# A change to a kernel

A Trainium2 kernel in Tile. Each change is traced through the code before it is run; then its result is given, and at the end why.

## The inputs

From the reference program:

~~~python
D_MODEL = 1024
BATCH = 1
SEQ = 512
DEPTH = 2
N_MEM = 256
NORM_EPS = 1e-6
NEG_INF = -1e30
ATTN_BLOCK = 128
LRU_WIDTH = 1024
LRU_BLOCKS = 16
LRU_BLOCK_DIM = LRU_WIDTH // LRU_BLOCKS
CONV_WIDTH = 4
LRU_C = 8.0
LRU_A_MIN = 0.9
LRU_A_MAX = 0.999
DIL_GROUPS = ((128, 1), (512, 4), (2048, 16))
DIL_HEADS = 4
DIL_HEAD_DIM = 128
DIL_WIDTH = DIL_HEADS * DIL_HEAD_DIM
DIL_QKV = len(DIL_GROUPS) * DIL_WIDTH
MEM_HEADS = 4
MEM_HEAD_DIM = 64
MEM_WIDTH = MEM_HEADS * MEM_HEAD_DIM
NSA_HEADS = 16
NSA_KV_GROUPS = 2
NSA_HEADS_PER_GROUP = NSA_HEADS // NSA_KV_GROUPS
NSA_HEAD_DIM = 64
NSA_WIDTH = NSA_HEADS * NSA_HEAD_DIM
NSA_KV = NSA_KV_GROUPS * NSA_HEAD_DIM
CMP_BLOCK = 32
CMP_STRIDE = 16
SLC_BLOCK = 64
SLC_TOP_N = 8
WIN_SIZE = 512
PHI_HIDDEN = 256
SEL_FORCE = 1e6
N_EVEN = (DEPTH + 1) // 2
N_ODD = DEPTH // 2
HAWK_IN_SPLITS = (LRU_WIDTH, LRU_WIDTH, DIL_QKV, DIL_QKV, DIL_QKV, DIL_WIDTH, MEM_WIDTH, MEM_WIDTH)
HAWK_IN = sum(HAWK_IN_SPLITS)
MEM_LEN = 256
def setup_inputs(seed=0):
    out = dict(first_inputs(seed))
    for name, value in second_inputs(seed + 1).items():
        if name != "x":
            out[name + "_2"] = value
    return out
def setup_inputs(seed=0):
    import zlib
    import numpy as np
    out = dict(_drawn_inputs(seed))
    spreads = {}
    factors = {'hawk_norm': 5.693,
     'hawk_gate_a_b': 8.0,
     'hawk_gate_x_b': 8.0,
     'hawk_mem_norm': 8.0,
     'nsa_norm': 7.273,
     'nsa_pe_k': 8.0,
     'nsa_pe_v': 2.949,
     'nsa_mem_norm': 8.0,
     'mem_2': 3.609,
     'lambda_q1_2': 4.649,
     'lambda_k1_2': 4.924,
     'lambda_q2_2': 8.0,
     'lambda_k2_2': 6.804,
     'diff_subln_g_2': 38.924,
     'w_mem_kv_2': 3.529,
     'w_br_mem_2': 3.528,
     'router_bias_2': 6.895}
    for name, (base, spread) in spreads.items():
        noise = np.random.default_rng([zlib.crc32(name.encode()), seed]).standard_normal(out[name].shape)
        drawn = base * np.exp(spread * noise) if base else spread * noise
        out[name] = __import__('jax').numpy.asarray(drawn.astype(out[name].dtype))
    for name, factor in factors.items():
        out[name] = (out[name] * factor).astype(out[name].dtype)
    return out
~~~

## The kernel

This version passes the check below. Parts that the changes do not touch are left out, as marked.

~~~python
import math
from contextlib import ExitStack, contextmanager
import concourse.bass as bass
import concourse.tile as tile
from concourse import mybir
from concourse.masks import make_identity
F32 = mybir.dt.float32
F32R = mybir.dt.float32r
BF16 = mybir.dt.bfloat16
I32 = mybir.dt.int32
AF = mybir.ActivationFunctionType
OP = mybir.AluOpType
AX = mybir.AxisListType
PSUM = bass.MemoryType.PSUM
DRAM = bass.MemoryType.DRAM
P = 128
T = 512
D = 1024
# ... lines 19 to 28 left out
ALPHA = 4.0 ** 0.25
N_OV = 7
RAW = 6, 2
ORDER = (0, 2, 1, 2, 0, 2, 2, 1, 2, 0, 2, 1)
SLOTS = (16 + N_OV) * P
T2 = (26, 30, 45, 26)
def slopes(n):
    return [float(2.0 ** (-8.0 * (i + 1) / n)) for i in range(n)]
class K:
    def __init__(self, tc, I, es):
        self.tc, self.nc, self.I = tc, tc.nc, I
        pool = lambda name, bufs=1, **kw: es.enter_context(tc.tile_pool(name=name, bufs=bufs, **kw))
        self.cp = pool("const")
        self.wp = pool("work")
        self.dp = pool("dram", space=DRAM)
        self.n = 0
        self.later = []
    @contextmanager
    def phase(self, name, t2, e=0, r=0, pj=3, ps=2, pt=2, po=1):
        old = getattr(self, "ph", None), getattr(self, "pp", None), getattr(self, "bufs", None)
        self.bufs = {"t2": t2, "e": e, "r": r, "pj": pj, "ps": ps, "pt": pt, "po": po}
        with self.tc.tile_pool(name=name, bufs=1) as self.ph:
            with self.tc.tile_pool(name=name + "p", bufs=1, space=PSUM) as self.pp:
                yield
        self.ph, self.pp, self.bufs = old
    def t2(self, dt=F32, name="t"):
        return self.ph.tile([P, 512], dt, name=name, tag="t2", bufs=self.bufs["t2"])
    def rt(self, name="r", dt=F32):
# ... lines 57 to 62 left out
    def x2(self):
        return [self.t2(F32, "x") for _ in range(2)]
    def small(self, shape, dt=F32, name="s", bufs=3):
        return self.ph.tile([P] + list(shape), dt, name=name, tag=name, bufs=bufs)
    def pj(self, name="pj"):
        return self.pp.tile([P, 512], F32, name=name, tag="pj", bufs=self.bufs["pj"])
    def ps(self, name="ps"):
        return self.pp.tile([P, 512], F32, name=name, tag="ps", bufs=self.bufs["ps"])
    def pt(self, name="pt"):
        return self.pp.tile([P, 512], F32, name=name, tag="pt", bufs=self.bufs["pt"])
    def po(self, name="po"):
        return self.pp.tile([P, 512], F32, name=name, tag="po", bufs=self.bufs["po"])
    def hi(self, out, src, scale=1.0, bias=None):
        if bias is not None or not isinstance(scale, float):
            self.nc.scalar.activation(out, src, AF.Identity, bias=0.0 if bias is None else bias, scale=scale)
        elif scale == 1.0:
            self.nc.scalar.copy(out, src)
        else:
            self.nc.scalar.activation(out, src, AF.Copy, scale=scale)
    def lo(self, out, src, h, scale=1.0):
        if isinstance(scale, float) and scale == 1.0:
            self.nc.vector.tensor_tensor(out, src, h.bitcast(F32), op=OP.subtract)
        else:
            self.nc.vector.scalar_tensor_tensor(out, src, scale, h.bitcast(F32), op0=OP.mult, op1=OP.subtract)
    def split(self, src, scale=1.0, name="y"):
        h, l = self.t2(F32R, name + "h"), self.t2(F32R, name + "l")
        n = src.shape[-1]
        self.hi(h[:, :n], src, scale)
        self.lo(l[:, :n], src, h[:, :n], scale)
        return h, l
    def chunk(self, pieces, kt=4):
        raw = self.wp.tile([P, 4, 256], F32, name="wr", tag="wr", bufs=4)
        wh = self.wp.tile([P, 4, 256], F32R, name="wh", tag="wh", bufs=3)
        wl = self.wp.tile([P, 4, 256], F32R, name="wl", tag="wl", bufs=3)
        c = 0
        for ap in pieces:
            n = ap.shape[1]
            self.nc.sync.dma_start(raw[:, :kt, c:c + n], ap.rearrange("(k p) c -> p k c", p=P))
            c += n
        self.nc.scalar.copy(wh[:, :kt, :c], raw[:, :kt, :c])
        ins = self.nc.vector.tensor_tensor(wl[:, :kt, :c], raw[:, :kt, :c], wh[:, :kt, :c].bitcast(F32), op=OP.subtract)
        if self.later:
            with self.tc.issue_after(ins.ins):
                self.later.pop()()
        return wh, wl
    def wcols(self, W, c0, n=256, k0=0, kt=8):
        out = []
        for k in range(0, kt, 4):
            m = min(4, kt - k)
            r0 = (k0 + k) * P
            ws = W if isinstance(W, list) else [(W, c0, n)]
            h, l = self.chunk([w[r0:r0 + m * P, a:a + b] for w, a, b in ws], m)
            out += [(h[:, i], l[:, i]) for i in range(m)]
        return out
    def mm3(self, ps, a, b, first, last):
        mm = self.nc.tensor.matmul
        mm(ps, a[0], b[0], start=first, stop=False)
        mm(ps, a[0], b[1], start=False, stop=False)
        mm(ps, a[1], b[0], start=False, stop=last)
    def fm(self, w, x, n=512, cols=2):
        for j in range(cols):
            ps = self.pj()
            for k in range(len(w)):
                self.mm3(ps[:, :n], [v[:, j * P:(j + 1) * P] for v in w[k]], [v[:, :n] for v in x[k]],
                         k == 0, k == len(w) - 1)
            yield ps
    def tm(self, w, x, tok, ps):
        n = ps.shape[-1]
        for k in range(len(w)):
            self.mm3(ps, [tok(v) for v in x[k]], [v[:, :n] for v in w[k]], k == 0, k == len(w) - 1)
    def tm2(self, w, x, toks, ps):
        n = ps.shape[-1] // len(toks)
        mm = self.nc.tensor.matmul
        for k in range(len(w)):
            for a, tok in enumerate(toks):
                d = ps[:, a * n:(a + 1) * n]
                end = k == len(w) - 1
                mm(d, tok(x[k][0]), w[k][0][:, :n], start=k == 0 and a == 0, stop=False, skip_group_check=True)
                mm(d, tok(x[k][0]), w[k][1][:, :n], start=False, stop=False, skip_group_check=True)
                mm(d, tok(x[k][1]), w[k][0][:, :n], start=False, stop=end, skip_group_check=True)
    def rsqrt(self, y, v, n):
        nc = self.nc
        t = self.small([16], name="rs")[:, :n]
# ... lines 146 to 155 left out
    def rms(self, x, eps=1e-6):
        nc = self.nc
        s = self.small([5], name="rms")
        out = self.x2()
# ... lines 160 to 162 left out
        nc.vector.tensor_scalar(s[:, 2:3], s[:, 2:3], 1.0 / D, eps, op0=OP.mult, op1=OP.add)
# ... lines 164 to 167 left out
    def features(self, xs, i0, out, g=None, b=None):
        nc = self.nc
        c = slice(i0 * P, (i0 + 2) * P)
        for k in range(0, 8, 2):
            ps = self.pt()
            for u in range(2):
                f = (k + u) % 4 * P
                for a in range(2):
                    nc.tensor.transpose(ps[:, (2 * u + a) * P:(2 * u + a + 1) * P], xs[a][k // 4][:, f:f + P], self.ident)
            for u in range(2):
                if len(out) < 8:
                    out.append(self.xt())
# ... lines 180 to 182 left out
                if b is not None:
                    t = self.t2(F32, "xb")[:, :256]
                    nc.vector.tensor_scalar(t, src, gk, b[:, k + u:k + u + 1], op0=OP.mult, op1=OP.add)
                    self.hi(h, t)
                    self.lo(l, t, h)
                else:
                    self.hi(h, src, gk)
                    self.lo(l, src, h, gk)
    def load_x(self, src, i):
        x = self.x2()
# ... lines 193 to 195 left out
    def constants(self):
        nc, I, cp = self.nc, self.I, self.cp
        self.ident = cp.tile([P, P], F32, name="ident")
        make_identity(nc, self.ident)
# ... lines 200 to 206 left out
        for r in rows:
            src = self.ph.tile([P, P], F32, name=f"vrow{len(self.vec)}")
            n = 0
            for name, a, m in r:
                ap = I[name]
                flat = bass.AP(tensor=ap.tensor, offset=ap.offset + a * P, ap=[[P, m], [1, P]])
# ... lines 213 to 215 left out
            nc.tensor.transpose(ps[:, :n], src[:n], self.ident[:n, :n])
# ... lines 217 to 234 left out
    def mem_x(self, name, gain, halves=None, pair=None):
        nc = self.nc
        def own():
            t = self.t2(F32R, "mx")
            return t[:, :256], t[:, 256:]
        pair = pair or own
        xs = []
        for i in range(2):
            m = (halves or self.x2)()
            for h in range(2):
                nc.sync.dma_start(m[h], self.I[name][0, i * P:(i + 1) * P, h * 512:(h + 1) * 512])
            xs.append(m if gain is None else self.rms(m))
        out = []
        for k in range(8):
            ps = self.pt()
            for i in range(2):
                nc.tensor.transpose(ps[:, i * P:(i + 1) * P], xs[i][k // 4][:, k % 4 * P:(k % 4 + 1) * P], self.ident)
            h, l = pair()
            g = 1.0 if gain is None else gain[:, k:k + 1]
            self.hi(h, ps[:, :256], g)
            self.lo(l, ps[:, :256], h, g)
            out.append((h, l))
        return out
    def mem_kv(self, x, W, hd):
# ... lines 259 to 261 left out
        for c in range(0, kw, 256):
# ... lines 263 to 265 left out
            for j, ps in enumerate(self.fm(w, x, n=256)):
                if hd == 128:
                    self.hi(h[j], ps[:, :256])
                    self.lo(l[j], ps[:, :256], h[j])
# ... lines 270 to 280 left out
        for c in range(0, kw, 256):
            w = self.wcols(W, kw + c)
            ps = self.pj()
            self.tm2(w, x, [lambda v, i=i: v[:, i * P:(i + 1) * P] for i in range(2)], ps)
            for i in range(2):
                nc.scalar.copy(vs[i][:, c:c + 256], ps[:, i * 256:(i + 1) * 256])
        return khs, kls, vs
    def dup(self, ps, hs, ls):
        for a in range(2):
            src = ps[a * 64:(a + 1) * 64]
            for b in range(2):
                self.hi(hs[a][b * 64:(b + 1) * 64], src)
            for b in range(2):
                self.lo(ls[a][b * 64:(b + 1) * 64], src, hs[a][a * 64:(a + 1) * 64])
    def qstack(self, ps, scale, n=512):
        out = []
        for a in range(2):
            q = self.t2(F32R, "q2")
            src = ps[a * 64:(a + 1) * 64, :n]
            hh = q[a * 64:(a + 1) * 64, :n]
            sc = scale[a] if isinstance(scale, list) else scale
            self.hi(hh, src, sc)
            self.lo(q[(1 - a) * 64:(2 - a) * 64, :n], src, hh, sc)
            out.append(q)
        return out
    def scores(self, ps, q, kh, kl, i, n):
        mm = self.nc.tensor.matmul
        c = slice(i * P, (i + 1) * P)
# ... lines 309 to 315 left out
    def softmax_neg(self, e, ps, bias, m, l, scale=1.0):
        nc = self.nc
        nc.vector.tensor_tensor_reduce(out=e, in0=ps, in1=bias, scale=scale, scalar=3e38, op0=OP.add, op1=OP.min,
                                       accum_out=m)
        nc.scalar.activation(e, e, AF.Exp, scale=-1.0, bias=m, accum_out=l)
    def mem_attn(self, q, kv, hd, h, po, half):
# ... lines 322 to 324 left out
        s = self.small([12], name="ms")
# ... lines 326 to 339 left out
        for j in range(2):
            pt = self.pt()
            for i in range(4):
                nc.tensor.transpose(pt[:, i * P:(i + 1) * P], e[:, i * 256 + j * P:i * 256 + (j + 1) * P], self.ident)
            t = self.t2(F32, "pT")
            nc.scalar.copy(t, pt)
            pts.append(t)
        for j in range(2):
            nc.tensor.matmul(po, vs[j][:, h * hd:(h + 1) * hd], pts[j], start=j == 0, stop=j == 1)
    def silu2(self, ps, n=512):
        nc = self.nc
        t = self.t2(F32, "sz")[:, :n]
        nc.scalar.activation(t, ps, AF.Tanh, scale=0.5)
        nc.vector.scalar_tensor_tensor(t, t, 1.0, ps, op0=OP.add, op1=OP.mult)
        return t
    def out_proj(self, y, W, k0, xs):
        nc = self.nc
        for c in range(0, D, 256):
            w = self.wcols(W, c, k0=k0, kt=len(y))
            for i in range(0, 4, 2):
                ps = self.pj()
# ... lines 361 to 382 left out
    def hawk(self, x, after, prep):
        nc, I = self.nc, self.I
        W = I["hawk_w_in"][0]
# ... lines 386 to 412 left out
        xs = [self.load_x(I["x"][0], i) for i in range(4)]
# ... lines 414 to 476 left out
    def dilated(self, W, x, sp, sl, nscale, dx, d1, d2):
        nc = self.nc
        st = [self.small([4, 2, 2], name=f"st{g}") for g in range(3)]
# ... lines 480 to 598 left out
        for ps in self.fm(self.wcols(W, c0), x):
# ... lines 600 to 611 left out
        nc, I = self.nc, self.I
        X = []
        for name, ps in (("nsa_pe_k", psk), ("nsa_pe_v", psv)):
# ... lines 615 to 625 left out
    def compress(self, X, out):
        nc, I = self.nc, self.I
        ph = self.pj()
        w1 = {}
        for c in range(4):
            for b, name in enumerate(("nsa_phi_k_w1", "nsa_phi_v_w1")):
                raw = self.wp.tile([P, 4, 256], F32, name="wr", tag="wr", bufs=4)
# ... lines 633 to 641 left out
        pt = self.pt()
        for k in range(2):
            nc.tensor.transpose(pt[:, k * P:(k + 1) * P], h[:, k * P:(k + 1) * P], self.ident)
        hT = self.t2(F32, "hT")
# ... lines 646 to 665 left out
    def nsa(self, x, src, kv, after, prep):
        nc, I, cp = self.nc, self.I, self.ph
        W = I["nsa_w_in"][0]
# ... lines 669 to 679 left out
        for b, ps in enumerate(self.fm(w, x)):
# ... lines 681 to 691 left out
        ps = next(self.fm(self.wcols(W, 1792, 128), x, cols=1))
        gl = self.t2(F32, "gl")
        nc.vector.tensor_copy(gl[:48], ps[:48])
        pt = self.pt()
# ... lines 696 to 733 left out
        xs = [self.load_x(src, i) for i in range(4)]
# ... lines 735 to 738 left out
        for j, ps in enumerate(self.fm(self.wcols(W, c * 256), x)):
            qs += self.qstack(ps, [-0.125 / sl[c * 4 + 2 * j + a] for a in range(2)])
            yield
        for ps in self.fm(self.wcols(W, 1840 + c * 256), x):
# ... lines 743 to 746 left out
    def nsa_head(self, c, a, q, sz, pair, env, yf):
# ... lines 748 to 756 left out
        st = self.small([2, 2, 4], name="nst")
        es = [self.et("ne") for _ in range(2)]
        for i in range(4):
# ... lines 760 to 762 left out
            lo = 32 if i == 3 else 0
# ... lines 764 to 816 left out
        pt = self.pt()
# ... lines 818 to 826 left out
    def rope_tables(self):
# ... lines 828 to 834 left out
        for j, f in enumerate(INV_FREQ):
# ... lines 836 to 858 left out
        for j, name in enumerate(("lambda_q1_2", "lambda_k1_2", "lambda_q2_2", "lambda_k2_2")):
            ap = self.I[name]
            nc.sync.dma_start(lq[:, j], bass.AP(tensor=ap.tensor, offset=ap.offset, ap=[[0, P], [1, P]]))
# ... lines 862 to 873 left out
    def rope(self, ps, ip, outs):
# ... lines 875 to 877 left out
        a, b = self.t2(F32, "ro"), self.t2(F32, "rp")
# ... lines 879 to 887 left out
        else:
            for i, o in enumerate(outs):
                v = lambda t: t[:, i * 256:(i + 1) * 256].rearrange("p (h d) -> p h d", h=4)[:, :, None, :].to_broadcast([P, 4, 2, 64])
                nc.vector.tensor_tensor(o.rearrange("p (h u d) -> p h u d", h=4, u=2), v(a), v(b), op=OP.add)
    def diff_proj(self, x, W, c, out):
        nc = self.nc
        def tok(w, ip):
            ps = self.pj()
            self.tm2(w, x, [lambda u, i=i: u[:, i * P:(i + 1) * P] for i in (2 * ip, 2 * ip + 1)], ps)
            return ps
        w = self.wcols(W, 1024 + c * 256)
        kr, qr = [], []
        for ip in range(2):
            t = [self.t2(F32, "kr") for _ in range(2)]
            self.rope(tok(w, ip), ip, t)
            kr += t
            yield
        w = self.wcols(W, c * 256)
        for ip in range(2):
            t = self.t2(F32, "qr")
            self.rope(tok(w, ip), ip, [t])
            qr.append(t)
            if ip == 0:
                ks = []
                for hh in range(4):
                    pt = self.pt()
                    for i in range(4):
                        nc.tensor.transpose(pt[:, i * P:(i + 1) * P], kr[i][:, hh * P:(hh + 1) * P], self.ident)
                    ks.append(self.split(pt, 1.0, "k"))
            yield
        w = self.wcols(W, 2048 + c * 256)
        vt, qs = [], []
        for ip in range(2):
            ps = tok(w, ip)
            v = self.t2(F32, "bv")
            nc.scalar.copy(v, ps)
            vt.append(v.rearrange("p (b c) -> p b c", b=2))
            if ip == 0:
                for pair in range(2):
                    pt = self.pt()
                    for i in range(4):
                        nc.tensor.transpose(pt[:, i * P:(i + 1) * P],
                                            qr[i // 2][:, (i % 2) * 256 + pair * P:(i % 2) * 256 + (pair + 1) * P], self.ident)
                    qs += self.qstack(pt, -0.125)
            else:
                out.append((qs, ks, vt))
            yield
    def diff_head(self, l, b, qkv, gs, ya):
# ... lines 936 to 938 left out
        st = self.small([2, 2, 4], name="dst")
        es = [self.et("be") for _ in range(2)]
        for i in range(4):
            n = (i + 1) * P
            m = max(256, n)
            for u in range(2):
# ... lines 945 to 947 left out
                self.softmax_neg(es[u][:, off[i]:off[i] + n], ps[:, :n], self.cm[:, 384 - i * P:384 - i * P + n],
                                 st[:, 0, u, i:i + 1], st[:, 1, u, i:i + 1])
        nc.vector.reciprocal(st[:, 1], st[:, 1])
        nc.vector.tensor_scalar(st[:, 1, 1], st[:, 1, 1], self.nlam[:, l:l + 1], None, op0=OP.mult)
        for i in range(4):
            o = slice(off[i], off[i] + (i + 1) * P)
            nc.vector.tensor_scalar(es[1][:, o], es[1][:, o], st[:, 1, 1, i:i + 1], None, op0=OP.mult)
            nc.vector.scalar_tensor_tensor(es[0][:, o], es[0][:, o], st[:, 1, 0, i:i + 1], es[1][:, o],
                                           op0=OP.mult, op1=OP.add)
        yield
        pts = {}
        for grp in ((0,), (1, 3), (2,)):
            pt = self.pt()
            t = self.t2(F32, "pT")
            o = 0
            for j in grp:
                for i in range(j, 4):
                    nc.tensor.transpose(pt[:, o:o + P], es[0][:, off[i] + j * P:off[i] + (j + 1) * P], self.ident)
                    pts[j, i] = t[:, o:o + P]
                    o += P
            nc.scalar.copy(t[:, :o], pt[:, :o])
# ... lines 969 to 973 left out
        ss = self.small([2, 4], name="ss")
        on = self.t2(F32, "on")
# ... lines 976 to 983 left out
        yield
        pt = self.pt()
        for i in range(4):
            nc.tensor.transpose(pt[:, i * P:(i + 1) * P], on[:, i * P:(i + 1) * P], self.ident)
        t = self.t2(F32, "yt")
        self.hi(t, pt, gs)
        ya.append(t)
    def diff_attn(self, l, x, W, fill):
        gs = self.small([1], name="gs", bufs=1)
# ... lines 993 to 1005 left out
    def conv_branch(self, l, x, W):
# ... lines 1007 to 1009 left out
        for c in range(2):
            us = []
            for ps in self.fm(self.wcols(W, 4096 + c * 256), x):
                u = self.t2(F32, "cu")
                nc.scalar.copy(u, ps)
                us.append(u)
            vs = []
            for j, ps in enumerate(self.fm(self.wcols(W, 3584 + c * 256), x)):
# ... lines 1018 to 1026 left out
                vs.append(v)
            for j, ps in enumerate(self.fm(self.wcols(W, 3072 + c * 256), x)):
                nc.vector.tensor_tensor(vs[j], vs[j], ps, op=OP.mult)
                y.append(self.split(vs[j]))
        return y
    def mem_branch2(self, kv, x, W):
        y = []
        for c in range(2):
            qs = [self.split(ps, float(128 ** -0.5), "q") for ps in self.fm(self.wcols(W, 4608 + c * 256), x)]
            for a in range(2):
                po = self.po()
                self.mem_attn(qs[a], kv, 128, 2 * c + a, po, 0)
                y.append(self.split(po))
        return y
    def gated(self, y, wb, gates, m):
        nc = self.nc
        for c in range(4):
            ts = gates(c)
            for j, ps in enumerate(self.fm(self.wcols(wb, c * 256, kt=len(y)), y)):
                t = ts[j]
                nc.vector.scalar_tensor_tensor(t, t, 1.0, ps, op0=OP.add, op1=OP.mult)
                if len(m) <= 2 * c + j:
                    m.append(t)
                else:
                    nc.vector.tensor_tensor(m[2 * c + j], m[2 * c + j], t, op=OP.add)
    def gates(self, b, c, x, W, ts):
        for ps in self.fm(self.wcols(W, 5120 + b * D + c * 256), x):
            t = self.t2(F32, "gt")
            self.nc.scalar.activation(t, ps, AF.Tanh, scale=0.5)
            ts.append(t)
            yield ts
# ... lines 1058 to 1070 stand in the diff
    def normal(self, r, st, vector=0):
        for h in range(2):
            if vector:
                self.nc.vector.tensor_scalar(r[h], r[h], st[0], st[1], op0=OP.subtract, op1=OP.mult)
            else:
                self.nc.scalar.activation(r[h], r[h], AF.Identity, scale=st[1], bias=st[2])
    def affine(self, out, n, gb, mul, add):
        for h in range(2):
            mul.tensor_tensor(out[h], n[h], gb[0][h], op=OP.mult)
            add.tensor_tensor(out[h], out[h], gb[1][h], op=OP.add)
    def bcast(self, ap, l=0):
        ts = []
        for h in range(2):
            t = self.t2(F32, "bc")
            self.nc.sync.dma_start(t, bass.AP(tensor=ap.tensor, offset=ap.offset + l * D + h * 512, ap=[[0, P], [1, 512]]))
            ts.append(t)
        return ts
    def block(self, l, x, src, kv, finish):
        nc, I = self.nc, self.I
        W = I["w_in_2"][l]
        halves = lambda t: [t[:, :512], t[:, 512:]]
        vec = lambda name: self.vec[name, 0][:, l * 8:(l + 1) * 8]
        with self.phase(f"mix{l}", t2=T2[2], e=4):
# ... lines 1094 to 1100 left out
            ya = [self.split(t) for t in ya]
# ... lines 1102 to 1106 left out
            mg = [self.split(t, 0.5) for t in m]
            gb = [self.bcast(I["ln1_g_2"], l), self.bcast(I["ln1_b_2"], l)]
            xs = [self.load_x(src, i) for i in range(4)]
# ... lines 1110 to 1113 left out
            self.out_pairs(mg, I["w_out_2"][l], 0, xs, ALPHA, lambda i: self.after_mix(l, xs, i, gb, pl, x1))
            rt = self.route(pl)
            kv = self.mem_kv(mx, I["w_mem_kv_2"][1], 128) if l == 0 else None
        with self.phase(f"moe{l}", t2=T2[3], pj=5, ps=0, pt=3, po=0):
            gb = [self.bcast(I["ln2_g_2"], l), self.bcast(I["ln2_b_2"], l)]
            f = self.moe(l, x1, rt)
# ... lines 1120 to 1122 left out
    def after_mix(self, l, xs, i0, gb, pl, x1):
        nc = self.nc
        vec = lambda name: self.vec[name, 0][:, l * 8:(l + 1) * 8]
        st = [self.ln_stats(xs[i0 + a]) for a in range(2)]
        yield
        for a in range(2):
            self.normal(xs[i0 + a], st[a], a)
        yield
        self.logits(xs[i0:i0 + 2], vec("ln1_g_2"), vec("ln1_b_2"), pl, i0)
        yield
        for a in range(2):
            t = self.x2()
            self.affine(t, xs[i0 + a], gb, nc.gpsimd, nc.gpsimd)
            h, lo = [self.wp.tile([P, D], F32R, name="x1", tag="xt", bufs=8) for _ in range(2)]
            for u in range(2):
                o = slice(u * 512, (u + 1) * 512)
                self.hi(h[:, o], t[u])
                self.lo(lo[:, o], t[u], h[:, o])
            x1[i0 + a] = h, lo
    def moe_constants(self):
# ... lines 1143 to 1149 left out
        self.ov = cp.tile([P, N_OV], F32, name="ov")
        nc.gpsimd.iota(self.ov, pattern=[[1, N_OV]], base=0, channel_multiplier=0, allow_small_or_imprecise_dtypes=True)
# ... lines 1152 to 1157 left out
        nc.gpsimd.memset(self.one16, 1.0)
        self.rb = cp.tile([P, 16], F32, name="rb")
        ap = self.I["router_bias_2"]
        nc.sync.dma_start(self.rb, bass.AP(tensor=ap.tensor, offset=ap.offset, ap=[[0, P], [1, 16]]))
        self.wrt = cp.tile([P, 8, 16], F32, name="wrt")
        nc.sync.dma_start(self.wrt, self.I["w_router_2"].rearrange("(k p) e -> p k e", p=P))
        self.yd = self.dp.tile([SLOTS, D], F32, name="yd")
    def clear_slots(self):
# ... lines 1166 to 1172 stand in the diff
        nc = self.nc
        bc = lambda u: u[:, :, None].to_broadcast([P, 4, 16])
        nc.vector.tensor_reduce(mx, v, axis=AX.X, op=OP.max)
        nc.vector.tensor_tensor(t, v, bc(mx), op=OP.is_equal)
        nc.vector.tensor_tensor(t, t, self.rev[:, None, :].to_broadcast([P, 4, 16]), op=OP.mult)
        m2 = self.small([4], name="fm2")
        nc.vector.tensor_reduce(m2, t, axis=AX.X, op=OP.max)
        nc.vector.tensor_tensor(oh, t, bc(m2), op=OP.is_equal)
    def logits(self, n, g, b, pl, i0):
        nc = self.nc
        xr = []
        for k in range(0, 8, 2):
            pt = self.pt()
            for u in range(2):
                for a in range(2):
                    f = (k + u) % 4 * P
                    nc.tensor.transpose(pt[:, (2 * u + a) * P:(2 * u + a + 1) * P], n[a][(k + u) // 4][:, f:f + P], self.ident)
            t = self.t2(F32, "xr")
            for u in range(2):
                if u:
                    nc.scalar.activation(t[:, 256:], pt[:, 256:], AF.Identity, scale=g[:, k + 1:k + 2], bias=b[:, k + 1:k + 2])
                else:
                    nc.vector.tensor_scalar(t[:, :256], pt[:, :256], g[:, k:k + 1], b[:, k:k + 1], op0=OP.mult, op1=OP.add)
            xr.append(t)
# ... lines 1197 to 1201 left out
    def route(self, pl):
        nc = self.nc
        tt = nc.vector.tensor_tensor
        keep = lambda shape, dt, name: self.wp.tile([P] + shape, dt, name=name, tag=name, bufs=1)
        sc, a, oh1, oh2, sm = [self.small([4, 16], name=f"rt{j}", bufs=1) for j in range(5)]
        q = self.small([4, 4], name="rq", bufs=1)
        bc = lambda v: v[:, :, None].to_broadcast([P, 4, 16])
        v4 = lambda t: t.rearrange("p i (g e) -> p i g e", g=4)
        tt(sc, pl[:, :64].rearrange("p (i e) -> p i e", i=4), self.rb[:, None, :].to_broadcast([P, 4, 16]), op=OP.add)
        self.first_max(sc, oh1, a, q[:, 0])
        tt(sc, sc, bc(q[:, 0]), op=OP.subtract)
        nc.scalar.activation(sc, sc, AF.Exp)
        gm = self.small([4, 4], name="rg", bufs=1)
        nc.vector.tensor_reduce(gm, v4(oh1), axis=AX.X, op=OP.max)
        nc.vector.scalar_tensor_tensor(v4(sm), v4(sc), 1.0, gm[:, :, :, None].to_broadcast([P, 4, 4, 4]), op0=OP.add,
                                       op1=OP.mult)
        nc.vector.scalar_tensor_tensor(sm, oh1, -4.0, sm, op0=OP.mult, op1=OP.add)
        self.first_max(sm, oh2, a, q[:, 1])
        sel = self.small([4, 16], BF16, name="rsel", bufs=1)
        tt(sel, oh1, oh2, op=OP.add)
# ... lines 1222 to 1226 left out
        rank = keep([4, 16], F32, "rank")
        p4 = pp[:, :64].rearrange("p (i e) -> p i e", i=4)
        nc.vector.scalar_tensor_tensor(rank, p4, 1.0, sel, op0=OP.add, op1=OP.mult)
        pos = self.small([4, 16], name="rpos", bufs=1)
        nc.vector.tensor_copy(pos, p4)
        pc = self.po()
        for i in range(4):
            nc.tensor.matmul(pc[:, :16], self.ones, sel[:, i], start=i == 0, stop=i == 3)
        cnt = self.small([4, 16], name="rc", bufs=1)
        nc.vector.tensor_copy(cnt[:, 0], pc[:, :16])
        wv = keep([2, 4], F32, "rw")
        tt(a, oh2, sc, op=OP.mult)
# ... lines 1239 to 1244 stand in the diff
        for lim in (256.5, 384.5):
            nc.vector.tensor_scalar(inc, cnt[:, 0], lim, None, op0=OP.is_gt)
            tt(nov, nov, inc, op=OP.add)
        nc.vector.tensor_tensor_scan(out=inc, data0=self.one16, data1=nov, initial=0.0, op0=OP.mult, op1=OP.add)
        tt(bse, inc, nov, op=OP.subtract)
        nc.vector.tensor_scalar(bse, bse, 128.0, 15.0 * 128.0, op0=OP.mult, op1=OP.add)
        tt(bse, bse, self.e128, op=OP.subtract)
        nc.vector.tensor_scalar(a, pos, 127.5, None, op0=OP.is_gt)
        tt(a, a, bse[:, None, :].to_broadcast([P, 4, 16]), op=OP.mult)
        tt(pos, pos, a, op=OP.add)
        tt(pos, pos, self.e128[:, None, :].to_broadcast([P, 4, 16]), op=OP.add)
        slot, slotf = keep([4, 2], I32, "rslot"), keep([2, 4], F32, "rslotf")
        for j, oh in enumerate((oh1, oh2)):
# ... lines 1258 to 1263 stand in the diff
        nc.vector.tensor_reduce(ebf[:, :N_OV], eb, axis=AX.X, op=OP.add)
        nc.vector.tensor_scalar(ebf[:, :N_OV], ebf[:, :N_OV], 15.0, None, op0=OP.min)
# ... lines 1266 to 1272 stand in the diff
            self.n += 1
            if self.n % 5 in (0, 2):
                raw = self.wp.tile([P, 2, 512], F32, name="wr", tag="wr", bufs=4)
            else:
                raw = self.ph.tile([P, 2, 512], F32, name="mr", tag="mr", bufs=RAW[0])
            if self.n % 2:
                wh = self.wp.tile([P, 2, 512], F32R, name="wh", tag="wh", bufs=3)
                wl = self.wp.tile([P, 2, 512], F32R, name="wl", tag="wl", bufs=3)
            else:
                wh = self.ph.tile([P, 2, 512], F32R, name="mh", tag="mh", bufs=RAW[1])
                wl = self.ph.tile([P, 2, 512], F32R, name="ml", tag="ml", bufs=RAW[1])
            self.nc.sync.dma_start(raw, ap[k * P:(k + 2) * P].rearrange("(k p) c -> p k c", p=P))
            self.nc.scalar.copy(wh, raw)
            self.nc.vector.tensor_tensor(wl, raw, wh.bitcast(F32), op=OP.subtract)
            out += [(wh[:, i], wl[:, i]) for i in range(2)]
# ... lines 1288 to 1294 stand in the diff
            pt = self.pt()
            for u in range(2):
                f = slice((k + u) * P, (k + u + 1) * P)
                for i in range(4):
# ... lines 1299 to 1305 stand in the diff
        oh = self.f4(F32R, "oh").rearrange("p (i a s) -> p i a s", i=4, a=2)
        for a in range(2):
            for i in range(4):
                eng.tensor_scalar(oh[:, i, a], self.iota, rank[:, i, e + a:e + a + 1], None, op0=OP.is_equal)
        return oh.rearrange("p i a s -> p i (a s)")
    def expert_up(self, xT, wg, wu):
# ... lines 1312 to 1321 stand in the diff
            self.last_pe = nc.tensor.transpose(pt[:, k * P:(k + 1) * P], hs[:, k * P:(k + 1) * P], self.ident)
        h, lo = self.split(pt, 1.0, "h")
        return [(h[:, k * P:(k + 1) * P], lo[:, k * P:(k + 1) * P]) for k in range(4)]
    def expert_down(self, hT, wd, yrow):
        nc = self.nc
        for c in range(2):
            py = self.pj()
            self.tm(self.wrows(wd[:, c * 512:(c + 1) * 512], 4), hT, lambda v: v, py)
            yo = self.t2(F32, "yo")
            nc.scalar.copy(yo, py)
# ... lines 1332 to 1360 stand in the diff
        with tc.If(nov > 0):
            with tc.For_i(0, nov, 1) as b:
# ... lines 1363 to 1377 stand in the diff
                g = self.f4(F32, "yg")
# ... lines 1379 to 1389 stand in the diff
        lam = self.vec["hawk_lambda", 0]
        s = self.ph.tile([P, 5, 8], F32, name="sp")
        a, z, z2, acc, out = [s[:, i] for i in range(5)]
        nc.scalar.activation(a, lam, AF.Abs)
        nc.scalar.activation(a, a, AF.Exp, scale=-1.0)
        nc.vector.tensor_scalar(z, a, 2.0, None, op0=OP.add)
        nc.vector.reciprocal(z, z)
        nc.vector.tensor_tensor(z, z, a, op=OP.mult)
# ... lines 1398 to 1407 left out
def body(tc, I, out, stop=None):
    with ExitStack() as es:
# ... lines 1410 to 1413 left out
        def feed(xs, x, gain, i):
            n = [k.rms(t) for t in xs[i:i + 2]]
            yield n
            k.features(n, i, x, gain)
            yield n
        def after_hawk(x):
            def after(xs, i):
                for a in range(2):
                    k.put(out[0] if stop == "hawk" else mid[0], i + a, xs[i + a])
                return feed(xs, x, vec("nsa_norm"), i)
            return after
        def after_nsa(x):
            def after(xs, i):
                if stop in ("nsa", "nsa1"):
                    for a in range(2):
                        k.put(out[0], i + a, xs[i + a])
                    return
                for n in feed(xs, x, vec("final_norm"), i):
                    yield
                for a in range(2):
                    for h in range(2):
                        nc.gpsimd.tensor_tensor(n[a][h], n[a][h], fg[h], op=OP.mult)
                    k.put(mid[1], i + a, n[a])
            return after
# ... lines 1438 to 1444 stand in the diff
                    k.put(out[0] if stop == "ln1" else mid[2], i + a, f[i + a])
            return after
# ... lines 1447 to 1453 stand in the diff
                else:
                    for h in range(2):
                        nc.vector.scalar_tensor_tensor(t[h], t[h], st[0], gb[0][h], op0=OP.subtract, op1=OP.mult)
                        nc.vector.scalar_tensor_tensor(t[h], t[h], st[1], gb[1][h], op0=OP.mult, op1=OP.add)
                k.put(out[0], i + a, t)
        src = mid[0]
        x = []
        if stop and stop.endswith("1"):
            src = I["hawk_out"][0]
            with k.phase("pre", t2=40, e=2, r=2):
# ... lines 1464 to 1468 left out
                xs = [k.load_x(src, i) for i in range(4)]
                for i in range(0, 4, 2):
                    n = [k.rms(t) for t in xs[i:i + 2]] if stop == "nsa1" else xs[i:i + 2]
# ... lines 1472 to 1476 left out
        else:
            with k.phase("hawk", t2=T2[0], e=4, r=11):
                xs = [k.load_x(I["x"][0], i) for i in range(4)]
                k.constants()
                for i in range(0, 4, 2):
                    for _ in feed(xs, x, vec("hawk_norm"), i):
                        pass
                x2 = []
                half = lambda: [k.rt("ml") for _ in range(2)]
                def pair():
                    t = k.rt("mx", F32R)
                    return t[:, :256], t[:, 256:]
                mx = k.hawk(x, after_hawk(x2), lambda: k.mem_x("mem", vec("nsa_mem_norm"), half, pair))
# ... lines 1490 to 1492 left out
                x = x2
        if stop == "first1":
            src1 = src
        else:
            with k.phase("nsa", t2=T2[1], e=5, r=6):
                fg = k.bcast(I["final_norm"])
                x2 = []
                half = lambda: [k.rt("ml") for _ in range(2)]
# ... lines 1501 to 1507 left out
                mx = k.nsa(x, src, kv, after_nsa(x2), lambda: k.mem_x("mem_2", None, half, pair))
# ... lines 1509 to 1512 left out
                x = x2
        for l in range(2):
            x2 = []
            kv = k.block(l, x, src1, kv, final if l else between(x2))
# ... lines 1517 to 1519 left out
            x = x2
def kernel(**inputs):
    import numpy as np
    import concourse.bacc as bacc
    from concourse.bass_utils import run_bass_kernel_spmd
    nc = bacc.Bacc("TRN2", target_bir_lowering=False, num_devices=1)
    arrays, I = {}, {}
    for name, v in inputs.items():
        a = np.ascontiguousarray(v)
        arrays["in_" + name] = a
        I[name] = nc.dram_tensor("in_" + name, a.shape, mybir.dt.from_np(a.dtype), kind="ExternalInput").ap()
# ... lines 1531 to 1535 left out
~~~

## The check

Each version is built for the chip and then run in the instruction-level simulator with its race detector on. The run must end, and the outputs must be finite and agree with the reference within bounds. A version can fail by a data race, a semaphore race, a deadlock, NaN or inf, wrong values, a read of memory that it has not written, or a refusal by the build. The simulator fills memory that was never written with NaN and refuses most reads of bytes that still belong to an earlier tile. Tile gives a tile its slot at its first write; tiles of one tag take their slots in the order in which the code first writes them, while other ready work may be reordered; a deadlock over slots is found when the kernel is built.

## Change 1, to the kernel above

~~~diff
--- before.py
+++ after.py
@@ -1058,13 +1058,13 @@
     def gate_fill(self, x, W, ts):
         for c in range(4):
             yield from self.gates(0, c, x, W, ts)
-    def ln_stats(self, r):
+    def ln_stats(self, r, eps=1e-5):
         nc = self.nc
         s = self.small([20], name="ln")
         for h in range(2):
             nc.vector.bn_stats(s[:, h * 6:(h + 1) * 6], r[h])
         nc.vector.bn_aggr(s[:, 12:14], s[:, 0:12].rearrange("p (h c) -> p h c", h=2))
-        nc.vector.tensor_scalar(s[:, 14:15], s[:, 13:14], 1e-5, None, op0=OP.add)
+        nc.vector.tensor_scalar(s[:, 14:15], s[:, 13:14], eps, None, op0=OP.add)
         self.rsqrt(s[:, 15:16], s[:, 14:15], 1)
         nc.vector.scalar_tensor_tensor(s[:, 16:17], s[:, 12:13], -1.0, s[:, 15:16], op0=OP.mult, op1=OP.mult)
         return s[:, 12:13], s[:, 15:16], s[:, 16:17]
@@ -1166,7 +1166,7 @@
         nc = self.nc
         z = self.rt("zero")
         nc.gpsimd.memset(z, 0.0)
-        blocks = [self.yd[i * P:(i + 1) * P] for i in range(16, 16 + N_OV)]
+        blocks = [self.yd[i * P:(i + 1) * P] for i in range(15, 16 + N_OV)]
         self.later = [lambda d=d: nc.gpsimd.dma_start(d.rearrange("p (h c) -> p h c", h=2),
                                                       z[:, None, :].to_broadcast([P, 2, 512])) for d in blocks]
     def first_max(self, v, oh, t, mx):
@@ -1239,6 +1239,7 @@
         nc.vector.tensor_reduce(wv[:, 1], a, axis=AX.X, op=OP.add)
         nc.vector.tensor_scalar(wv[:, 0], wv[:, 1], 1.0, None, op0=OP.add)
         nc.vector.reciprocal(wv[:, 0], wv[:, 0])
+        nc.vector.tensor_scalar(wv[:, 0], wv[:, 0], 1.0 / ALPHA, None, op0=OP.mult)
         tt(wv[:, 1], wv[:, 1], wv[:, 0], op=OP.mult)
         nov, inc, bse = cnt[:, 1], cnt[:, 2], cnt[:, 3]
         nc.vector.tensor_scalar(nov, cnt[:, 0], 128.5, None, op0=OP.is_gt)
@@ -1258,6 +1259,10 @@
             tt(a, oh, pos, op=OP.mult)
             nc.vector.tensor_reduce(slotf[:, j], a, axis=AX.X, op=OP.add)
             nc.vector.tensor_copy(slot[:, :, j], slotf[:, j])
+        wl, w1 = keep([4], F32, "rwl"), self.small([4], name="rw1", bufs=1)
+        tt(wl, oh1[:, :, 15], wv[:, 0], op=OP.mult)
+        tt(w1, oh2[:, :, 15], wv[:, 1], op=OP.mult)
+        tt(wl, wl, w1, op=OP.add)
         eb = self.small([N_OV, 16], name="reb", bufs=1)
         tt(eb, inc[:, None, :].to_broadcast([P, N_OV, 16]), self.ov[:, :, None].to_broadcast([P, N_OV, 16]), op=OP.is_le)
         ebf = self.small([8], name="rebf", bufs=1)
@@ -1266,7 +1271,7 @@
         nc.vector.tensor_copy(ebf[:, 7:8], inc[:, 15:16])
         ovi = keep([8], I32, "rovi")
         nc.vector.tensor_copy(ovi, ebf)
-        return slot, slotf, rank, wv, ovi
+        return slot, slotf, rank, wv, wl, ovi
     def wrows(self, ap, kt):
         out = []
         for k in range(0, kt, 2):
@@ -1288,7 +1293,7 @@
         return out
     def f4(self, dt=F32R, name="f4"):
         return self.ph.tile([P, D], dt, name=name, tag="f4", bufs=6)
-    def expert_in(self, xs, oh, n):
+    def expert_in(self, xs, oh, n, wide=False):
         nc = self.nc
         xT = []
         for k in range(0, 8, 2):
@@ -1299,7 +1304,13 @@
                     for part in range(2):
                         nc.tensor.matmul(pt[:, u * n:(u + 1) * n], xs[i][part][:, f], oh[:, i], start=i == 0 and part == 0,
                                          stop=i == 3 and part == 1)
-            h, lo = self.split(pt[:, :2 * n], 1.0, "xg")
+            if wide:
+                w = self.f4(F32R, "xg")
+                h, lo = w[:, :512], w[:, 512:]
+                self.hi(h[:, :2 * n], pt[:, :2 * n])
+                self.lo(lo[:, :2 * n], pt[:, :2 * n], h[:, :2 * n])
+            else:
+                h, lo = self.split(pt[:, :2 * n], 1.0, "xg")
             xT += [(h[:, u * n:(u + 1) * n], lo[:, u * n:(u + 1) * n]) for u in range(2)]
         return xT
     def expert_slots(self, rank, e, eng):
@@ -1312,10 +1323,10 @@
         nc = self.nc
         pg, pu = self.pj(), self.pj()
         whole = lambda v: v
-        self.tm(self.wrows(wg, 8), xT, whole, pg)
+        self.tm(wg, xT, whole, pg)
         hs = self.t2(F32, "hs")
         nc.scalar.activation(hs, pg, AF.Silu)
-        self.tm(self.wrows(wu, 8), xT, whole, pu)
+        self.tm(wu, xT, whole, pu)
         nc.vector.tensor_tensor(hs, hs, pu, op=OP.mult)
         pt = self.pt()
         for k in range(4):
@@ -1332,29 +1343,44 @@
             nc.scalar.dma_start(yrow[:, c * 512:(c + 1) * 512], yo)
     def moe(self, l, xs, rt):
         nc, I, tc = self.nc, self.I, self.tc
-        slot, slotf, rank, wv, ovi = rt
+        slot, slotf, rank, wv, wl, ovi = rt
         W = [I[n][l] for n in ("w_exp_gate_2", "w_exp_up_2", "w_exp_down_2")]
-        xT = self.expert_in(xs, self.expert_slots(rank, 0, nc.vector), 256)
+        oh = self.expert_slots(rank, 0, nc.vector)
+        xT = self.expert_in(xs, oh, 256)
         hT = None
-        for e in range(16):
-            if e % 2 == 0:
-                nx = self.expert_in(xs, self.expert_slots(rank, e + 2, nc.gpsimd), 256) if e < 14 else None
+        f = []
+        for e in range(15):
+            if e % 2 == 0 and e < 14:
+                oh = self.expert_slots(rank, e + 2, nc.gpsimd)
+                nx = self.expert_in(xs, oh, 256)
             o = e % 2 * P
-            h2 = self.expert_up([[v[:, o:o + P] for v in t] for t in xT], W[0][e], W[1][e])
+            h2 = self.expert_up([[v[:, o:o + P] for v in t] for t in xT], self.wrows(W[0][e], 8), self.wrows(W[1][e], 8))
+            if e == 13:
+                after = self.last_pe
+            if e == 14:
+                for i in range(4):
+                    with tc.issue_after(after.ins):
+                        f.append(self.x2())
+                        for h in range(2):
+                            o = slice(h * 512, (h + 1) * 512)
+                            nc.gpsimd.tensor_tensor(f[i][h], xs[i][0][:, o].bitcast(F32), xs[i][1][:, o].bitcast(F32), op=OP.add)
             if e:
                 self.expert_down(hT, W[2][e - 1], self.yd[(e - 1) * P:e * P])
             hT = h2
             if e % 2:
                 xT = nx
-        self.expert_down(hT, W[2][15], self.yd[15 * P:16 * P])
-        f = []
+        self.expert_down(hT, W[2][14], self.yd[14 * P:15 * P])
+        wg = self.wrows(W[0][15], 8)
+        pt = self.pt()
         for i in range(4):
-            with tc.issue_after(self.last_pe.ins):
-                f.append(self.x2())
-                for h in range(2):
-                    o = slice(h * 512, (h + 1) * 512)
-                    nc.gpsimd.tensor_tensor(f[i][h], xs[i][0][:, o].bitcast(F32), xs[i][1][:, o].bitcast(F32), op=OP.add)
-                    nc.scalar.activation(f[i][h], f[i][h], AF.Copy, scale=ALPHA)
+            nc.tensor.transpose(pt[:, i * P:(i + 1) * P], oh[:, i, P:].bitcast(F32), self.ident)
+        ct = self.t2(F32R, "ct")
+        nc.scalar.copy(ct, pt)
+        pw = self.pt()
+        for i in range(4):
+            nc.tensor.matmul(pw[:, :1], oh[:, i, P:].bitcast(F32), wl[:, i:i + 1], start=i == 0, stop=i == 3)
+        ws = self.small([1], name="ws", bufs=1)
+        nc.vector.tensor_copy(ws, pw[:, :1])
         cur = self.small([P], name="cur", bufs=1)
         nc.vector.tensor_scalar(cur, self.iota, 16.0 * P - 1.0, None, op0=OP.add)
         nov = nc.values_load(ovi[0:1, 7:8], min_val=0, max_val=N_OV)
@@ -1363,15 +1389,16 @@
                 ev = nc.values_load(ovi[0:1, bass.ds(b, 1)], engines=[mybir.EngineType.SP], min_val=0, max_val=15)
                 row = b * P + 16 * P
                 we = [w[bass.ds(ev, 1)].rearrange("o k c -> (o k) c") for w in W]
-                oh = self.f4(F32R, "oh").rearrange("p (i a s) -> p i a s", i=4, a=2)
+                ob = self.f4(F32R, "oh").rearrange("p (i a s) -> p i a s", i=4, a=2)
                 for i in range(4):
-                    nc.vector.tensor_scalar(oh[:, i, 1], cur, slotf[:, 0, i:i + 1], None, op0=OP.is_equal)
-                    nc.vector.scalar_tensor_tensor(oh[:, i, 0], cur, slotf[:, 1, i:i + 1], oh[:, i, 1].bitcast(F32),
+                    nc.vector.tensor_scalar(ob[:, i, 1], cur, slotf[:, 0, i:i + 1], None, op0=OP.is_equal)
+                    nc.vector.scalar_tensor_tensor(ob[:, i, 0], cur, slotf[:, 1, i:i + 1], ob[:, i, 1].bitcast(F32),
                                                    op0=OP.is_equal, op1=OP.add)
                 nc.vector.tensor_scalar(cur, cur, float(P), None, op0=OP.add)
-                xT = self.expert_in(xs, oh.rearrange("p i a s -> p i (a s)"), 256)
-                xT = [[v[:, :P] for v in t] for t in xT]
-                self.expert_down(self.expert_up(xT, we[0], we[1]), we[2], self.yd[bass.ds(row, P)])
+                xo = self.expert_in(xs, ob.rearrange("p i a s -> p i (a s)"), 256, True)
+                xo = [[v[:, :P] for v in t] for t in xo]
+                self.expert_down(self.expert_up(xo, self.wrows(we[0], 8), self.wrows(we[1], 8)), we[2],
+                                 self.yd[bass.ds(row, P)])
         gs = []
         for i in range(4):
             for j in range(2):
@@ -1379,11 +1406,24 @@
                 nc.gpsimd.indirect_dma_start(out=g, out_offset=None, in_=self.yd,
                                              in_offset=bass.IndirectOffsetOnAxis(ap=slot[:, i, j:j + 1], axis=0))
                 gs.append(g)
+        hT = self.expert_up([[v[:, P:] for v in t] for t in xT], wg, self.wrows(W[1][15], 8))
         for i in range(4):
             for j in range(2):
                 for h in range(2):
                     nc.vector.scalar_tensor_tensor(f[i][h], gs[2 * i + j][:, h * 512:(h + 1) * 512], wv[:, j, i:i + 1],
                                                    f[i][h], op0=OP.mult, op1=OP.add)
+        y = []
+        for c in range(2):
+            py = self.pj()
+            self.tm(self.wrows(W[2][15][:, c * 512:(c + 1) * 512], 4), hT, lambda v: v, py)
+            y.append(self.split(py, ws, "yl"))
+        for p in range(0, 4, 2):
+            for h in range(2):
+                for i in range(p, p + 2):
+                    ps = self.pj()
+                    for part in range(2):
+                        nc.tensor.matmul(ps, ct[:, i * P:(i + 1) * P], y[h][part], start=part == 0, stop=part == 1)
+                    nc.vector.tensor_tensor(f[i][h], f[i][h], ps, op=OP.add)
         return f
     def softplus_neg(self):
         nc = self.nc
@@ -1438,7 +1478,7 @@
         def between(x):
             def after(f, i, gb, g, b):
                 for t in f[i:i + 2]:
-                    k.normal(t, k.ln_stats(t))
+                    k.normal(t, k.ln_stats(t, 1e-5 / ALPHA ** 2))
                 k.features(f[i:i + 2], i, x, g, b)
                 for a in range(2):
                     k.affine(f[i + a], f[i + a], gb, nc.gpsimd, nc.gpsimd)
@@ -1447,7 +1487,7 @@
         def final(f, i, gb, g, b):
             for a in range(2):
                 t = f[i + a]
-                st = k.ln_stats(t)
+                st = k.ln_stats(t, 1e-5 / ALPHA ** 2)
                 if i + a < 3:
                     k.normal(t, st)
                     k.affine(t, t, gb, nc.vector, nc.gpsimd)
~~~

### Trace

1. The hunks in the diff's order.
   - `ln_stats` takes `eps`.
   - `clear_slots` zeroes yd blocks 15..22, so 8 closures instead of 7.
   - `route` scales `wv[:, 0]` by 1/ALPHA, and adds `wl` (work pool, tag "rwl", [P,4]) and `w1`.
   - `expert_in` gains `wide`, which takes xg from tag "f4" (6 slots) instead of "t2".
   - `expert_up` takes weights that are already loaded.
   - `moe` runs 15 experts in its main loop. `oh` and `xT` of pair 14/15 are kept. `wg = self.wrows(W[0][15], 8)` is loaded before the `tc.If`, and `ct`, `pw` and `ws` are made there. The overflow loop uses `ob`, `xo` and wide. After it, expert 15 runs and is added by matmul.
   - `between` and `final` pass `1e-5 / ALPHA ** 2`.

2. Normalisation scale. Before, f = ALPHA·x + Σ w·y. After, f = x + Σ (w/ALPHA)·y, which is the old value divided by ALPHA. Its variance is divided by ALPHA², and eps is divided likewise, so the normalised result is equal. `wv[:, 1]` is multiplied by `wv[:, 0]` after the scaling, so both weights carry 1/ALPHA. Is `wl` built from scaled weights? Its lines come after, so yes. This closes.

3. Zeroed rows. Does the gather read yd rows 1920..2047, which expert 15 no longer writes? The list starts at `range(15, 16 + N_OV)`, so block 15 is zeroed by one of the 8 closures. Each chunk call pops one, and one `wcols` with kt=8 makes two chunk calls. Where `clear_slots` is called is not printed; one more pop is small against the number of chunks. Tokens of expert 15 with pos below 128 gather zeros and receive their share through `ct`. Tokens with pos at or above 128 have a slot in block 16 or later and still use the loop.

4. Expert 15's combination. `oh` after e=12 is `expert_slots(rank, 14, ...)`, shape [P,4,256], and its columns P: belong to expert 15. The transposes use F32 views and fill `pt` as [slot, token] for i=0..3, 512 columns, one bank. `pw[:, :1]` is oh.T @ wl over K=128 tokens and four accumulating steps, giving one weight per slot. `ws` is [P,1]. `split(py, ws, "yl")` takes the non-float branch in both `hi` and `lo`. `ct[:, i*P:(i+1)*P]` as stationary has K=slots and M=tokens, and `y[h][part]` is 512 wide, so one bank. VectorE then reads `f` from SBUF and `ps` from PSUM, one PSUM input, which is legal.

5. Loop indices. At e=12 `nx` is pair 14/15; at e=13 `xT = nx`. At e=14 no new `nx` is made and o=0. The inner `o = slice(...)` at e=14 overwrites o only after `h2` is built. `after` is set at e=13. Post-loop `v[:, P:]` of the [P,256] views selects expert 15. No fault here.

6. t2 slots, limit 26. Across the overflow loop these stay live: gb 4, f 8, xT 8, ct 1, making 21. The loop needs hs 1, h and l 2, and yo, so 5 remain for it. The wide branch keeps xg out of t2. f4: `oh` is last read by `pw` before the loop. In the loop ob 1 + xg 4 = 5 of 6. Afterwards 8 yg tiles share 6 slots. Gather 6 waits for the first two `scalar_tensor_tensor`s, which sit behind expert 15's vector work; none of that work needs a gather. Both tags close.

7. Weight slots. Tags "wh"/"wl" have 3 slots, "mh"/"ml" have `RAW[1]` = 2. `wrows` increments `self.n` per pair of k tiles, odd n taking wh/wl and even n taking mh/ml. `wrows(W[0][15], 8)` has k = 0, 2, 4, 6, so four consecutive n: always two odd and two even. `wg` therefore holds 2 of 3 wh slots and 2 of 2 mh slots, whatever n is at that point. When are they read? Only by `self.tm(wg, xT, whole, pg)` inside `hT = self.expert_up([[v[:, P:] ...` which stands after the `tc.If`/`tc.For_i` block and after the gathers.

8. What does the loop body ask for? `self.wrows(we[0], 8)` takes two wh and two mh tiles, `wrows(we[1], 8)` the same, and the two `wrows(..., 4)` one of each: 6 wh and 6 mh per trip. First trip, first even n: `wh = self.ph.tile(..., tag="mh", bufs=RAW[1])`, first written by `nc.scalar.copy(wh, raw)`. Both mh slots hold `wg` tiles that are still to be read. The release of the older one depends on matmuls placed after the loop. The matmuls after the loop come after the loop's copies. This is a cycle: copy in loop, slot release, post-loop matmul, end of loop, copy in loop.

9. Could the wait be met because nov may be 0 at run time? The body is scheduled when the kernel is built, so its tiles need slots whatever nov is. Could ready work be moved to break it? The `If` contents form a discrete unit and outside instructions cannot be interleaved with them, so once the unit is entered the post-loop matmul cannot run within it. Could the matmuls into `pg` be hoisted whole before the unit? Their inputs are ready before it, but nothing printed forces that order, and the code order puts the unit first. This remains the only escape.

10. Contrast with the main loop. There, two `wrows(…, 8)` are also written before `expert_up`: 4 mh tiles on 2 slots. The third mh copy waits for the first `tm` into `pg`, which needs only the first four weight tiles, so PE can proceed while that copy waits and the slots return. The same holds within the overflow body on its own. What differs for `wg` is that its reader lies beyond the control-flow unit. In the old version the last weights were consumed by `expert_down` of expert 15 before the `If`, leaving every slot releasable.

11. Weighing. The arithmetic (scale, eps, one-hot combination, zeroed block) closes, and the t2 and f4 counts fit. The open fault is `wg` kept across the overflow loop with both mh slots, while the loop writes new mh tiles. It arises independently of the data and would be met first, at build, before any value is computed. The forecast is a slot deadlock, with the hoisting of post-loop matmuls as the residual doubt.

Verdict before the run: it deadlocks (chance of passing: 25 in 100).

### Result

The version deadlocked.

~~~text
DeadlockException: Deadlock detected!
Tile wh_18967 (needed by I-18853, BassTileConditionalBlock from kernel.py::1387) is waiting for a slot of tag 'wh' (without tag= or offset=, a tile's tag is its name) of pool 'work' (bufs=3); only 2 of that tag's slots are held (by wh_18800, wh_18812), but this control-flow block can't start until as many are free as its body uses.
If the tiles on a line above must be live at the same time, raise bufs= for their tag or give some of them another tag.
  line 1572, in kernel: with tile.TileContext(nc) as tc:
~~~

## Trying a fix

Steps 7 and 8 found this. The message shows tag `wh`: with bufs=3, wh_18800 and wh_18812 fit the two `wh` tiles of `wg`. The body writes six and only one slot is free, so block I-18853 cannot start. The load must follow the block, as its reader does.

~~~diff
--- before.py
+++ after.py
@@ -1371,5 +1371,4 @@
                 xT = nx
         self.expert_down(hT, W[2][14], self.yd[14 * P:15 * P])
-        wg = self.wrows(W[0][15], 8)
         pt = self.pt()
         for i in range(4):
@@ -1407,4 +1406,5 @@
                                              in_offset=bass.IndirectOffsetOnAxis(ap=slot[:, i, j:j + 1], axis=0))
                 gs.append(g)
+        wg = self.wrows(W[0][15], 8)
         hT = self.expert_up([[v[:, P:] for v in t] for t in xT], wg, self.wrows(W[1][15], 8))
         for i in range(4):
~~~

No weight tile now lives across the block, so `wh`, `wl`, `mh` and `ml` can all be freed before it. After it, `wg` and the up weights take slots in the main loop's order. The tightest count is t2: 21 live tiles plus five in the body make exactly 26. The body's five f4 tiles fit six slots. A further fault in expert 15's addition, hidden until now, is the remaining risk, and a smaller one than the fault removed. Chance of passing: 82 in 100.

The patched version passed the check.

The patched version passed, in the simulator and not on a chip, so `wg` held across the block was the fault; expert 15's addition showed no second one. The patch cures it: the load now follows the `tc.If` block. It gives up the change's early load of expert 15's gate weights. Larger `bufs` for the four split tags, which the message suggests, is untried, and its space is not counted here.

## Why change 1 failed

The deciding rule is in the message: a control-flow block "can't start until as many are free as its body uses". A tile whose reader stands behind the block and cannot move ahead of it keeps its slot until after it. The reader cannot move ahead: `pg` has tag `pj`, whose tiles are first written in code order, after the body's. Before the change, each `wh`, `wl`, `mh` and `ml` tile written before the block had its last read before it.

On a chip. The build stops while the instructions are being ordered, so no program exists and nothing reaches a chip.

The trace in hindsight. The forecast of a deadlock was right, and step 7 decided it. Step 8's cycle, "copy in loop, slot release, post-loop matmul, end of loop, copy in loop", is false in its first link: the block itself cannot start. The message names `wh`, where steps 8 and 11 look to `mh`. Step 9's "This remains the only escape" is false, since hoisting the matmuls is no escape: the first-write order stated in the check keeps `pg` behind the body's `pj` tiles. The count of 6 and 6 per trip holds. Step 3 rested in part on the unprinted call of `clear_slots`; the patched version, which leaves that part as it was, passed.

To carry over. When tiles are written before a Tile `If` or loop block and their last read does not come before the block, count the slots that they hold in each tag against what the block's body needs before it can start.
